# A change to a kernel

A Trainium2 kernel in raw Bass. Each change is traced through the code before it is run; then its result is given, and at the end why.

## The inputs

From the reference program:

~~~python
D_MODEL = 2048
BATCH = 1
SEQ = 256
DEPTH = 1
D_MIX = D_MODEL
SSM_WIDTH = D_MIX // 2
SSM_GROUP = 16
SSM_GROUPS = SSM_WIDTH // SSM_GROUP
SSM_STATE = 64
NSA_WIDTH = D_MIX - SSM_WIDTH
HEAD_DIM = 64
NSA_HEADS = NSA_WIDTH // HEAD_DIM
KV_HEADS = 4
Q_PER_KV = NSA_HEADS // KV_HEADS
KV_WIDTH = KV_HEADS * HEAD_DIM
CMP_BLOCK = 32
CMP_STRIDE = 16
CMP_HIDDEN = 256
SLC_BLOCK = 64
SLC_TOPK = 16
WINDOW = 512
Q_BLOCK = 128
SLC_Q_BLOCK = 64
REL_BUCKETS = 32
REL_MAX_DIST = 128
D_FF = 4 * D_MODEL
EPS = 1e-6
NEG = -1e30
FORCED_SCORE = 1e4
D_IN = SSM_WIDTH + NSA_WIDTH + 6 * KV_WIDTH + 3 * NSA_HEADS
kernel_name = "hymba_s5_nsa_hybrid_block"
~~~

The reference program's inputs, by name, type and shape:

~~~text
x: float32 [1, 256, 2048]
norm1_w: float32 [1, 2048]
w_in: float32 [1, 2048, 3632]
ssm_a_re: float32 [1, 64, 64]
ssm_a_im: float32 [1, 64, 64]
ssm_log_dt: float32 [1, 64]
ssm_b_re: float32 [1, 64, 64, 16]
ssm_b_im: float32 [1, 64, 64, 16]
ssm_c_re: float32 [1, 64, 16, 64]
ssm_c_im: float32 [1, 64, 16, 64]
ssm_d: float32 [1, 64, 16]
w_glu: float32 [1, 1024, 1024]
b_glu: float32 [1, 1024]
pe_ck: float32 [1, 32, 64]
w_ck1: float32 [1, 2048, 256]
w_ck2: float32 [1, 256, 64]
pe_cv: float32 [1, 32, 64]
w_cv1: float32 [1, 2048, 256]
w_cv2: float32 [1, 256, 64]
w_out: float32 [1, 2048, 2048]
norm2_w: float32 [1, 2048]
w_up: float32 [1, 2048, 8192]
w_down: float32 [1, 8192, 2048]
rel_table: float32 [32, 16]
norm_f_w: float32 [2048]
~~~

## The kernel

This version passes the check below. Parts that the changes do not touch are left out, as marked.

~~~python
import math
from contextlib import ExitStack
import numpy as np
import concourse.bass as bass
from concourse import mybir
SEQ, D = 256, 2048
TILES = SEQ // 128
KT = D // 128
HEADS, HD, KV = 16, 64, 4
D_IN = 3632
N_CMP, CMP_PAD = 15, 16
D_FF = 4 * D
FF_HALF = D_FF // 2
PAIRS, OCTETS = 32, 8
BUCKETS, MAX_DIST = 32, 128
EPS = 1e-6
NEG = -1e30
MAGIC = 12582912.0
TWO_PI_DOWN = 6.283185
INV_2PI = 1.0 / (2.0 * math.pi)
C1, C2 = 6.28125, 0.001934051513671875
C3 = 2.0 * math.pi - C1 - C2
PACK = {}
# ... lines 24 to 29 left out
PACK_W = _at
BIAS_W = 384
DIST_W = 768
def hybrid_layer(nc, x, w_in, w_glu, w_out, w_up, w_down, w_ck1, w_cv1, nf, params, bc, buckets, out):
    fp32, f32r = mybir.dt.float32, mybir.dt.float32r
    ACT, ALU, AX = mybir.ActivationFunctionType, mybir.AluOpType, mybir.AxisListType
    x_v = x.rearrange("(t p) n -> p t n", p=128)
    out_v = out.rearrange("(t p) n -> p t n", p=128)
    BIAS_PITCH = 128 * (BIAS_W + 1)
    bias_dram = nc.dram_tensor("bias_rows", [HEADS, BIAS_PITCH], fp32, kind="Internal").ap()
    IN_CHUNKS = [0, 1, 4, 2, 3, 5, 6]
    STREAM = []
    def four(kind, c):
        STREAM.extend((kind, c, g) for g in range(4))
# ... lines 44 to 50 left out
    for c in range(2):
        STREAM.extend(("glu", c, g) for g in range(2))
    OUT_ORDER = [(0, 0), (0, 1), (0, 2), (1, 0), (1, 1), (0, 3), (1, 2), (1, 3)]
    OUT_ORDER += [(c, g) for c in (2, 3) for g in range(4)]
    STREAM.extend(("out", c, g) for c, g in OUT_ORDER)
    out_end = [max(i for i, (c, _) in enumerate(OUT_ORDER) if c == cc) for cc in range(4)]
    N0 = len(STREAM)
    is_split = [k != "cmp" for k, _, _ in STREAM]
    split_no = [sum(is_split[:s]) for s in range(N0)]
    SP0 = sum(is_split)
# ... lines 61 to 63 left out
    SLOTS = 4
    def width(s):
        return KT * 48 if STREAM[s][0] == "gate" else 2048
    ctx = ExitStack()
    with ctx:
        BASE = 16512
        K = 1024
        def at(name, shape, dt, off):
            return nc.alloc_sbuf_tensor_at(name, shape, dt, offset=BASE + int(off * K))
        def sem(name):
            return ctx.enter_context(nc.semaphore(name))
# ... lines 75 to 77 left out
        AH = at("act_hi", [128, KT, 256], f32r, 48)
        AL = at("act_lo", [128, KT, 256], f32r, 64)
        X = at("x_rows", [128, TILES, D], fp32, 80)
# ... lines 81 to 87 left out
        BL = at("b_T", [128, OCTETS, 2, 128], fp32, 96)
        CL = at("c_blocks", [128, 2, PAIRS, 32], fp32, 104)
        CS = [at(f"cos_sin{i}", [128, 2, 2, 256], fp32, 112 + 4 * i) for i in range(2)]
# ... lines 91 to 101 left out
        flat = at("blocks_flat", [128, 2, KT, 64], fp32, 140)
        hidk = at("hidden_k", [128, 2, KV, 32], fp32, 156.25)
        hidv = at("hidden_v", [128, 2, KV, 4, 32], fp32, 148)
        o = 157.25
        def small(name, shape):
            nonlocal o
            n = 4 * int(np.prod(shape[1:]))
            n = (n + 31) // 32 * 32
            t = at(name, shape, fp32, o)
            o += n / K
            return t
# ... lines 113 to 123 left out
        BD = at("b_blocks", [128, 2, PAIRS, 32], fp32, 172)
        bias = at("bias_neg", [128, HEADS, 256], fp32, 164)
        biasc = at("bias_cmp_neg", [128, TILES, HEADS, CMP_PAD], fp32, 180)
        M = at("rot_prod", [128, 2, 2, 256], fp32, 182)
        W = at("rot_in", [128, 2, 256], fp32, 186)
        Z = [at(f"scan{i}", [128, 2, 256], fp32, 188 + 2 * i) for i in range(2)]
        N = [at(f"back_prod{i}", [128, 2, 2, 256], fp32, 192 + 4 * i) for i in range(2)]
        S = [at(f"state{i}", [128, 2, 256], fp32, 200 + 2 * i) for i in range(2)]
        ZH = at("z_hi", [128, OCTETS, 256], f32r, 182)
        ZL = at("z_lo", [128, OCTETS, 256], f32r, 190)
# ... lines 134 to 137 left out
        bprod = at("b_prod", [128, 4, PAIRS, 16], fp32, 184)
        st = at("ssm_stay", [128, 2, PAIRS], fp32, 206)
        spare = at("spare", [128, 3], fp32, 206.375)
        rs = at("row_stats", [128, 3, 2], fp32, 206.5)
        parts = at("row_parts", [128, TILES, 4], fp32, 206.625)
        MH = at("mlp_hi", [128, 32, 256], f32r, 96)
        ML = at("mlp_lo", [128, 32, 256], f32r, 128)
        RT = [at(f"relu{i}", [128, 4, 256], fp32, 164 + 4 * i) for i in range(2)]
        SQ = [at(f"squared{i}", [128, 4, 256], fp32, 172 + 4 * i) for i in range(2)]
        NF = at("norm_f", [128, D], fp32, 182)
        junk_mlp = at("junk_mlp", [128, 512], fp32, 164)
        def P(name):
            return par[:, PACK[name][0]:PACK[name][1]]
        ident = P("ident")
        tv = P("tv")
        G = [ctx.enter_context(nc.psum_tensor(f"gemm{i}", [128, 2, 512], fp32)) for i in range(2)]
        BU = [ctx.enter_context(nc.psum_tensor(f"bu{i}", [128, 2, 256], fp32)) for i in range(2)]
        OB = ctx.enter_context(nc.psum_tensor("o_bank", [128, 512], fp32))
        YB = ctx.enter_context(nc.psum_tensor("y_bank", [128, 512], fp32))
        hid_ps = OB[0:64, :]
        TB = [BU[0][:, :, :].rearrange("p a b -> p (a b)"), BU[1][:, :, :].rearrange("p a b -> p (a b)"),
# ... lines 159 to 161 left out
        YT = [OB[:, 0:256], YB[:, 0:256]]
# ... lines 163 to 165 left out
        hi_ready, lo_ready, piece_used = sem("hi_ready"), sem("lo_ready"), sem("piece_used")
# ... lines 167 to 171 left out
        ss_ready, std_ready, rinv_ready, diag_ready = (sem(n) for n in (
            "ss_ready", "std_ready", "rinv_ready", "diag_ready"))
        own_sums = sem("own_sums")
        sum_ready, root_loaded, gate_T = sem("sum_ready"), sem("root_loaded"), sem("gate_T")
        h_tr, h_hi, h_lo = sem("h_tr"), sem("h_hi"), sem("h_lo")
        u_ready, kc_ready, q_ready, gate_ready, kv_ready = (sem(n) for n in (
            "u_ready", "kc_ready", "q_ready", "gate_ready", "kv_ready"))
# ... lines 179 to 186 left out
        qk_done, lg_ready, exp_ready, pT_done, pT_out, pv_done = (sem(n) for n in (
            "qk_done", "lg_ready", "exp_ready", "pT_done", "pT_out", "pv_done"))
# ... lines 189 to 192 left out
        x_added = sem("x_added")
# ... lines 194 to 196 left out
        STEPS = []
# ... lines 198 to 216 left out
        PROD = [("in", c) for c in range(5)] + [("gate", 0), ("in", 5), ("in", 6)]
        prod_no = {p: i for i, p in enumerate(PROD)}
        AFTER = {("in", 0, 0): [("coef_trig", 0), ("coef", 0)], ("in", 0, 1): [("bias_c", 0), ("c_blocks", 0)],
                 ("in", 0, 2): [("b_blocks", 0)], ("in", 0, 3): [("tab", 0), ("b_T", 0)]}
        SLOT_END = {("in", 4, 0): [("hidden", 0), ("hid_T", 0)],
# ... lines 222 to 253 left out
        G0, O0 = first_piece[("glu", 0)], first_piece[("out", 0)]
        def split(s):
            STEPS.append(("split", s))
        AT_HEAD = dict(zip((2, 3, 4, 5, 9, 11, 14, 16, 17), range(G0, O0 + 5)))
# ... lines 258 to 280 left out
            for c, last in enumerate((3, 5)):
                if last <= h < last + 4:
                    STEPS.append((("glu_gate", "glu_mul", "glu_hi", "glu_lo")[h - last], c))
        for s in range(O0 + 5, O0 + 16):
            if s > O0 + 5:
                split(s)
            STEPS.append(("product", s))
            for c in range(3):
                late = 1 if c == 0 else 0
                if s - O0 == out_end[c] + 1 + late:
                    STEPS.append(("add", c))
                if s - O0 == out_end[c] + 2 + late:
                    STEPS.append(("sum", c))
        STEPS.extend([("mlp_split", 0), ("add", 3), ("root", 0), ("sum", 3)])
        EVAC = {0: (u_ready, 2), 1: (u_ready, 4), 2: (kc_ready, 4), 3: (q_ready, 2), 4: (q_ready, 4),
                5: (gate_ready, 1), 6: (kv_ready, 5), 7: (kv_ready, 10)}
        block = ctx.enter_context(nc.Block())
        def compress_layout(copy, b, half):
            v = b[64 * half:64 * half + 64, :, :].rearrange("p a (m t q) -> p (a m) t q", m=2, q=2)
            for par_ in range(2):
                copy(kcat[64 * par_:64 * par_ + 64, 0:1024].rearrange("p (k h t) -> p k h t", h=2, t=128)[:, :, half, :],
                     v[:, :, :, par_], kc_ready)
        def key_layout(copy, b, a, half):
            for to in range(2):
                copy(kdup[a][64 * to:64 * to + 64, half::2, :],
                     b[64 * half:64 * half + 64, 0, :].rearrange("p (m t) -> p m t", m=2), kv_ready)
# ... lines 307 to 312 left out
            def source(kind, c, g):
                if kind == "in":
                    n = IN_CHUNKS[c]
                    return w_in[g * 512:(g + 1) * 512, n * 512:(n + 1) * 512].rearrange("(k p) n -> p k n", p=128)
                if kind == "gate":
                    return w_in[:, 3584:D_IN].rearrange("(k p) n -> p k n", p=128)
                if kind == "cmp":
                    w = (w_ck1, w_cv1)[c]
                    return w[g * 1024:(g + 1) * 1024, :].rearrange("(k p) n -> p k n", p=128)
                w = w_glu if kind == "glu" else w_out
                return w[g * 512:(g + 1) * 512, c * 512:(c + 1) * 512].rearrange("(k p) n -> p k n", p=128)
            def load_piece(s):
                kind, c, g = STREAM[s]
                src = source(kind, c, g)
                if s >= SLOTS:
                    sp.wait_ge(piece_used, s - SLOTS + 1)
                n = src.shape[1] * src.shape[2]
                dst = raw[s % SLOTS][:, 0:n].rearrange("p (k n) -> p k n", n=src.shape[2])
                sp.dma_start(dst, src).then_inc(piece_in[s % SLOTS], 16)
# ... lines 332 to 397 left out
            def back_products(k):
                pool.wait_ge(ssm_scan, 2 * k + 2)
                if k == 0:
                    pool.wait_ge(bias_out, 16)
                    pool.wait_ge(bias_mm, 3)
                if k >= 2:
                    pool.wait_ge(ssm_state, 2 * (k - 1))
                cs = CS[(k // 2) % 2]
                for i in range(2):
                    pool.tensor_tensor(N[k % 2][:, i, :, :], Z[k % 2][:, :, :],
                                       cs[:, i, k % 2, :].unsqueeze(1).to_broadcast([128, 2, 256]),
                                       ALU.mult).then_inc(ssm_back, 1)
# ... lines 410 to 431 left out
        def _(act):
# ... lines 433 to 436 left out
            def square_sum(junk_, v, part):
                nc.scalar.activation(junk_, v, ACT.Square, accum_out=part).then_inc(ss_ready, 1)
            def load_root(n):
                nc.scalar.activation(spare[:, n:n + 1], eps_ap, ACT.Sqrt).then_inc(root_loaded, 1)
            def root(n):
                act.wait_ge(sum_ready, n + 1)
                nc.scalar.activation(rs[:, 1, :], rs[:, 0, :], ACT.Sqrt, scale=1.0 / D,
                                     bias=eps_ap).then_inc(std_ready, 1)
            def h_transposed(n, gain, pairs=range(KT // 2)):
                for kp in pairs:
                    act.wait_ge(h_tr, 8 * n + kp + 1)
                    for j in range(2):
                        k = 2 * kp + j
                        nc.scalar.activation(AH[:, k, :], TB[kp % 4][:, j * 256:(j + 1) * 256], ACT.Copy,
                                             scale=gain[:, k:k + 1]).then_inc(h_hi, 1)
            def split_hi(s, no, slot_value):
                slot = s % SLOTS
                act.wait_ge(piece_in[slot], slot_value)
                if no >= 2:
                    act.wait_ge(piece_used, used_before(no - 2))
                n = width(s)
                nc.scalar.activation(whi[no % 2][:, 0:n], raw[slot][:, 0:n], ACT.Copy).then_inc(hi_ready, 1)
            split_piece = [s for s in range(N0) if is_split[s]]
            def first_splits():
                split_hi(0, 0, 16)
                h_transposed(0, P("n1"), range(0, KT // 4))
                split_hi(1, 1, 16)
                h_transposed(0, P("n1"), range(KT // 4, KT // 2))
            def used_before(no):
                return split_piece[no] + 1
# ... lines 467 to 506 left out
            def act_copy(dst, src, signal):
                nc.scalar.activation(dst, src, ACT.Copy).then_inc(signal, 1)
            def table_trig(h):
                act.wait_ge(tab_work, 5 * h + 5)
                if h >= 2:
                    act.wait_ge(ssm_back, 4 * (h - 1))
                cs = CS[h % 2]
                nc.scalar.activation(cs[:, 1, :, :], turn[:, :, :], ACT.Sin, scale=TWO_PI_DOWN).then_inc(tab_trig, 1)
                nc.scalar.activation(whole[:, :, :], turn[:, :, :], ACT.Abs).then_inc(tab_trig, 1)
                act.wait_ge(tab_trig, 3 * h + 2)
                nc.scalar.activation(cs[:, 0, :, :], whole[:, :, :], ACT.Sin, scale=-TWO_PI_DOWN,
                                     bias=half_pi_ap).then_inc(tab_trig, 1)
            def mlp_split(i, base, j, per):
                s = base + j
                no = SP0 + (base - N0) + j
                slot = s % SLOTS
                act.wait_ge(piece_in[slot], i * (4 * per) + 16 * (s // SLOTS + 1))
                act.wait_ge(piece_used, i * per + (s - 1))
                nc.scalar.activation(whi[no % 2][:, :], raw[slot][:, :], ACT.Copy).then_inc(hi_ready, 1)
            for step, i in STEPS:
# ... lines 527 to 589 left out
                elif step == "glu_gate":
                    c = i
                    act.wait_ge(piece_used, G0 + 2 * c + 2)
                    for m in range(4):
                        n = 4 * c + m
                        nc.scalar.activation(mixv[c][:, m, :], G[1][:, m // 2, (m % 2) * 256:(m % 2 + 1) * 256],
                                             ACT.Sigmoid, bias=P("bglu")[:, n:n + 1]).then_inc(sg_ready, 1)
                elif step == "glu_hi":
                    c = i
                    act.wait_ge(mix_ready, c + 1)
                    nc.scalar.activation(AH[:, 4 * c:4 * c + 4, :], mixv[c][:, :, :], ACT.Copy).then_inc(mix_hi, 1)
                elif step == "yT":
                    act.wait_ge(pv_done, 2 * i + 2)
                    nc.scalar.activation(AH[:, 8 + i, :], YT[i % 2], ACT.Copy).then_inc(yt_hi, 1)
                elif step == "mlp_split":
                    mlp_split(0, N0, 0, 0)
                elif step == "root":
                    load_root(1)
                elif step == "sum":
                    for t in range(TILES):
                        act.wait_ge(x_added, 2 * i + t + 1)
                        act.wait_ge(ss_ready, 2 + 2 * i + t)
                        square_sum(junk[0][:, 0:512], X[:, t, 512 * i:512 * i + 512], parts[:, t, i:i + 1])
                elif step == "qk":
# ... lines 614 to 626 left out
                elif step == "pT":
                    act.wait_ge(pT_done, 2 * i + 1)
                    if i >= 2:
                        act.wait_ge(pv_done, i - 1)
                    nc.scalar.activation(pT[i % 2][:, 0, :], TB[0][:, 0:384], ACT.Copy).then_inc(pT_out, 1)
            root(1)
            h_transposed(1, P("n2"), range(0, KT // 4))
            mlp_split(0, N0, 1, 0)
            h_transposed(1, P("n2"), range(KT // 4, KT // 2))
            def last_sums(c):
                for t in range(TILES):
                    act.wait_ge(x_added, 16 + 2 * c + t + 1)
                    act.wait_ge(ss_ready, 10 + 2 * c + t)
                    square_sum(junk_mlp[:, :], X[:, t, 512 * c:512 * c + 512], parts[:, t, c:c + 1])
            def relu(i, f, c, per):
                act.wait_ge(piece_used, i * (4 * per) + (N0 + 64 * f + 4 * c + 4))
                if f or c > 0:
                    act.wait_ge(sq_ready, i * per + max(8 * f + c - 1, 1))
                nc.scalar.activation(RT[c % 2][:, :, :].rearrange("p m t -> p (m t)"),
                                     G[c % 2][:, :, :].rearrange("p a n -> p (a n)"),
                                     ACT.Relu).then_inc(relu_ready, 1)
            def squared_hi(i, f, c, per, dst):
                act.wait_ge(sq_ready, i * per + (8 * f + c + 1))
                if f and isinstance(i, int) and c == 0:
                    act.wait_ge(piece_used, N0 + 64)
                nc.scalar.activation(dst, SQ[c % 2][:, :, :], ACT.Copy).then_inc(mlp_hi, 1)
            for f in range(2):
                up0 = N0 + 64 * f
                for j in range(8):
                    if f or j >= 2:
                        mlp_split(0, up0, j, 0)
                    if j == 4:
                        nc_relu = relu(0, f, 0, 0)
                    if j == 5:
                        squared_hi(0, f, 0, 0, MH[:, 0:4, :])
                with act.Fori(0, 3) as i:
# ... lines 663 to 697 left out
        def _(dve):
            V = nc.vector
# ... lines 700 to 702 left out
            def link(ins):
                n[0] += 1
                ins.then_inc(coef_step, 1)
                dve.wait_ge(coef_step, n[0])
# ... lines 707 to 721 left out
            def row_scales(k, n_parts):
                V.tensor_reduce(out=rs[:, 0, :], in_=parts[:, :, 0:n_parts], axis=AX.X, op=ALU.add).then_inc(sum_ready, 1)
                dve.wait_ge(std_ready, k + 1)
                V.reciprocal(rs[:, 1, :], rs[:, 1, :]).then_inc(rinv_ready, 1)
                dve.wait_ge(rinv_ready, k + 1)
                if k < 2:
                    for t in range(TILES):
                        V.tensor_scalar(diag[:, t, :], ident, rs[:, 1, t:t + 1], None, ALU.mult).then_inc(diag_ready, 1)
            def h_transposed(k, gain, tiles=range(KT)):
                for kt in tiles:
                    kp = kt // 2
                    dve.wait_ge(h_hi, 16 * k + 2 * kp + 2)
                    V.scalar_tensor_tensor(out=AL[:, kt, :], in0=TB[kp % 4][:, (kt % 2) * 256:(kt % 2 + 1) * 256],
                                           scalar=gain[:, kt:kt + 1], in1=AH[:, kt, :].bitcast(fp32), op0=ALU.mult,
                                           op1=ALU.subtract).then_inc(h_lo, 1)
            for j in range(2):
                dve.wait_ge(x_in[2 * j + 1], 16)
                v = X[:, 1, 1024 * j:1024 * j + 1024]
                V.tensor_tensor_reduce(out=junk[1][:, :], in0=v, in1=v, scale=1.0, scalar=0.0,
                                       op0=ALU.mult, op1=ALU.add, accum_out=parts[:, 1, j:j + 1]).then_inc(own_sums, 1)
                dve.wait_ge(own_sums, j + 1)
            dve.wait_ge(ss_ready, 2)
# ... lines 744 to 762 left out
            def c_in_blocks():
                dve.wait_ge(zeroed, 4)
                dve.wait_ge(bc_in, 16)
                for half in range(2):
                    p = slice(64 * half, 64 * half + 64)
                    w = slice(16 * half, 16 * half + 16)
                    V.tensor_copy(CL[p, 0, :, w], bcr[p, 2, :, :]).then_inc(c_blocks, 1)
                    V.tensor_scalar(CL[p, 1, :, w], bcr[p, 3, :, :], -1.0, None, ALU.mult).then_inc(c_blocks, 1)
            def b_in_blocks():
                dve.wait_ge(b_prod, 4)
                for half in range(2):
                    p = slice(64 * half, 64 * half + 64)
                    w = slice(16 * half, 16 * half + 16)
                    V.tensor_tensor(BD[p, 0, :, w], bprod[p, 0, :, :], bprod[p, 1, :, :], ALU.subtract).then_inc(b_blocks, 1)
                    V.tensor_tensor(BD[p, 1, :, w], bprod[p, 2, :, :], bprod[p, 3, :, :], ALU.add).then_inc(b_blocks, 1)
            def split_lo(s, no):
                dve.wait_ge(hi_ready, no + 1)
                n = width(s)
                V.tensor_tensor(wlo[s % SLOTS][:, 0:n], raw[s % SLOTS][:, 0:n], whi[no % 2][:, 0:n].bitcast(fp32),
                                ALU.subtract).then_inc(lo_ready, 1)
# ... lines 783 to 807 left out
            def turned_states(k):
                dve.wait_ge(ssm_back, 2 * k + 2)
                if k >= 2:
                    dve.wait_ge(y_done, k - 1)
                b = N[k % 2]
                V.tensor_tensor(S[k % 2][:, 0, :], b[:, 0, 0, :], b[:, 1, 1, :], ALU.subtract).then_inc(ssm_state, 1)
                V.tensor_tensor(S[k % 2][:, 1, :], b[:, 0, 1, :], b[:, 1, 0, :], ALU.add).then_inc(ssm_state, 1)
            def octet_out(q):
                dve.wait_ge(y_done, 4 * q + 4)
                V.scalar_tensor_tensor(out=uT[:, q, :], in0=uT[:, q, :], scalar=P("d")[:, q:q + 1],
                                       in1=YB[:, (q % 2) * 256:(q % 2 + 1) * 256], op0=ALU.mult,
                                       op1=ALU.add).then_inc(y_out, 1)
            def dve_copy(dst, src, signal):
                V.tensor_copy(dst, src).then_inc(signal, 1)
            CM = [0]
            def cmp_link(ins):
                CM[0] += 1
                ins.then_inc(cmp_step, 1)
                dve.wait_ge(cmp_step, CM[0])
            def mlp_split(i, base, j, per):
                no = SP0 + (base - N0) + j
                dve.wait_ge(hi_ready, i * per + (no + 1))
                slot = (base + j) % SLOTS
                V.tensor_tensor(wlo[slot][:, :], raw[slot][:, :], whi[no % 2][:, :].bitcast(fp32),
                                ALU.subtract).then_inc(lo_ready, 1)
            TH = TILES * HEADS
            for step, i in STEPS:
# ... lines 835 to 932 left out
                elif step == "glu_lo":
                    dve.wait_ge(mix_hi, i + 1)
                    V.tensor_tensor(AL[:, 4 * i:4 * i + 4, :], mixv[i][:, :, :],
                                    AH[:, 4 * i:4 * i + 4, :].bitcast(fp32), ALU.subtract).then_inc(mix_lo, 1)
                elif step == "yT":
                    dve.wait_ge(yt_hi, i + 1)
                    V.tensor_tensor(AL[:, 8 + i, :], YT[i % 2], AH[:, 8 + i, :].bitcast(fp32),
                                    ALU.subtract).then_inc(yt_lo, 1)
                elif step == "mlp_split":
                    mlp_split(0, N0, 0, 0)
                elif step == "add":
                    dve.wait_ge(piece_used, O0 + out_end[i] + 1)
                    if i == 0:
                        for j in range(2):
                            dve.wait_ge(x_in[2 * j + 1], 32)
                    for t in range(TILES):
                        v = X[:, t, 512 * i:512 * i + 512]
                        V.tensor_tensor(v, v, G[(i + 1) % 2][:, t, :], ALU.add).then_inc(x_added, 1)
            dve.wait_ge(ss_ready, 2 + 8)
            row_scales(1, 4)
            h_transposed(1, P("n2"), range(0, KT // 2))
            mlp_split(0, N0, 1, 0)
            h_transposed(1, P("n2"), range(KT // 2, KT))
            def square(i, f, cc, per):
                dve.wait_ge(relu_ready, i * per + (8 * f + cc + 1))
                if f or cc > 0:
                    dve.wait_ge(mlp_lo, i * per + max(8 * f + cc - 1, 1))
                V.tensor_tensor(SQ[cc % 2][:, :, :], RT[cc % 2][:, :, :], RT[cc % 2][:, :, :],
                                ALU.mult).then_inc(sq_ready, 1)
            def squared_lo(i, f, cc, per, dst, hi):
                dve.wait_ge(mlp_hi, i * per + (8 * f + cc + 1))
                V.tensor_tensor(dst, SQ[cc % 2][:, :, :], hi.bitcast(fp32), ALU.subtract).then_inc(mlp_lo, 1)
            def down_rows(i, f, cc, per, cols):
                dve.wait_ge(piece_used, i * (8 * per) + (N0 + 64 * f + 32 + 8 * cc + 8))
                bank = G[cc % 2]
                for t in range(TILES):
                    v = X[:, t, cols]
                    V.tensor_tensor(v, v, bank[:, t, :], ALU.add).then_inc(x_added, 1)
            def gain_rows(cc):
                dve.wait_ge(nf_in, 16)
                for t in range(TILES):
                    dve.wait_ge(ss_ready, 10 + 2 * cc + t + 1)
                    v = X[:, t, 512 * cc:512 * cc + 512]
                    V.tensor_tensor(v, v, NF[:, 512 * cc:512 * cc + 512], ALU.mult).then_inc(gained, 1)
            for f in range(2):
                up0 = N0 + 64 * f
                for j in range(8):
                    if f or j >= 2:
                        mlp_split(0, up0, j, 0)
                    if j == 0 and f == 1:
                        down_rows(0, 0, 3, 0, slice(1536, 2048))
                    if j == 4:
                        square(0, f, 0, 0)
# ... lines 986 to 1021 left out
        def _(pe):
            T_ = nc.tensor
            def mm(o_, l, r, start, stop):
                return T_.matmul(o_, l, r, start=start, stop=stop, skip_group_check=True)
            def three(o_, wh, wl, ah, al, start, stop, stationary):
                if stationary:
                    mm(o_, wh, ah, start, False)
                    mm(o_, wh, al, False, False)
                    return mm(o_, wl, ah, False, stop)
                mm(o_, ah, wh, start, False)
                mm(o_, ah, wl, False, False)
                return mm(o_, al, wh, False, stop)
            def norm_transposes(n):
                for kp in range(KT // 2):
                    if kp == 0:
                        pe.wait_ge(diag_ready, 2 * n + 2)
                    if kp >= 4:
                        pe.wait_ge(h_lo, 16 * n + 2 * (kp - 3))
                    for j in range(2):
                        for t in range(TILES):
                            k = 2 * kp + j
                            last = mm(TB[kp % 4][:, j * 256 + t * 128:j * 256 + (t + 1) * 128],
                                      X[:, t, k * 128:(k + 1) * 128], diag[:, t, :], True, True)
                    last.then_inc(h_tr, 1)
            pe.wait_ge(oh_in, 16)
            pe.wait_ge(par_in, 16)
            table = oh[:, DIST_W + BIAS_W:]
            mm(G[0][0:HEADS, 0, 0:BIAS_W], table, oh[:, DIST_W:DIST_W + BIAS_W], True, True).then_inc(bias_mm, 1)
            def bias_tiles(t):
                for n in range(CMP_PAD):
                    at_ = 512 + 128 * t - 16 * n - 31 if n < N_CMP else 0
                    col = (t * CMP_PAD + n) * HEADS
                    last = mm(G[1][:, 1, col:col + HEADS], oh[:, at_:at_ + 128], table, True, True)
                last.then_inc(bias_mm, 1)
            bias_tiles(0)
            norm_transposes(0)
            bias_tiles(1)
            pe.wait_ge(bias_row_ready, 1)
            def weights_tiles(s, no, k0, b, tiles, start, stop):
                wh, wl = whi[no % 2], wlo[s % SLOTS]
                for k in range(4):
                    for m in tiles:
                        w = slice(512 * k + 128 * m, 512 * k + 128 * m + 128)
                        last = three(b[:, m // 2, (m % 2) * 256:(m % 2 + 1) * 256], wh[:, w], wl[:, w],
                                     AH[:, k0 + k, :], AL[:, k0 + k, :],
                                     start and k == 0 and m % 2 == 0, stop and k == 3, True)
                return last
            def row_tiles(s, no, ah, al, b, width, start, stop):
                wh, wl = whi[no % 2], wlo[s % SLOTS]
                for k in range(4):
                    for t in range(TILES):
                        w = slice(512 * k, 512 * k + 512) if width == 512 else slice(512 * k + 256, 512 * k + 512)
                        o_ = b[:, t, :] if width == 512 else b[:, 1, t * 256:(t + 1) * 256]
                        first = start and k == 0 and (width == 512 or t == 0)
                        last = three(o_, wh[:, w], wl[:, w], ah(k)[:, t * 128:(t + 1) * 128],
                                     al(k)[:, t * 128:(t + 1) * 128], first, stop and k == 3, False)
                return last
            for step, i in STEPS:
                if step == "product":
# ... lines 1081 to 1091 left out
                    if kind == "glu":
# ... lines 1093 to 1099 left out
                        for k in range(4):
                            for m in range(4):
                                w = slice(512 * k + 128 * m, 512 * k + 128 * m + 128)
                                last = three(G[1][:, m // 2, (m % 2) * 256:(m % 2 + 1) * 256], wh[:, w], wl[:, w],
                                             ZH[:, 4 * g + k, :], ZL[:, 4 * g + k, :],
                                             g == 0 and k == 0 and m % 2 == 0, g == 1 and k == 3, True)
                        last.then_inc(piece_used, 1)
                        continue
                    if kind == "out":
                        if c == 0 and g == 0:
                            pe.wait_ge(sg_ready, 8)
                            pe.wait_ge(mix_lo, 2)
                        if c == 1 and g == 0:
                            pe.wait_ge(lg_ready, 4 * HEADS)
                        if c >= 2 and g == 0:
                            pe.wait_ge(x_added, 2 * (c - 1))
                        if g >= 2:
                            pe.wait_ge(yt_lo, 4 * (g - 1))
                        pe.wait_ge(lo_ready, split_no[s] + 1)
                        row_tiles(s, split_no[s], lambda k: AH[:, 4 * g + k, :], lambda k: AL[:, 4 * g + k, :],
                                  G[(c + 1) % 2], 512, g == 0, g == 3).then_inc(piece_used, 1)
                        continue
                    g_no = prod_no[(kind, c)]
                    b = G[g_no % 2]
# ... lines 1124 to 1127 left out
                    if kind == "gate":
                        pe.wait_ge(lo_ready, split_no[s] + 1)
                        wh, wl = whi[split_no[s] % 2], wlo[s % SLOTS]
                        for k in range(KT):
                            w = slice(48 * k, 48 * k + 48)
                            last = three(b[0:48, 0, 0:256], wh[:, w], wl[:, w], AH[:, k, :], AL[:, k, :],
                                         k == 0, k == KT - 1, True)
                        last.then_inc(piece_used, 1)
                        continue
                    pe.wait_ge(lo_ready, split_no[s] + 1)
                    if g_no == 0:
                        pe.wait_ge(h_lo, 4 * g + 4)
                    no = split_no[s]
                    if c in (5, 6):
# ... lines 1142 to 1144 left out
                    else:
                        last = weights_tiles(s, no, 4 * g, b, range(4), g == 0, g == 3)
                    last.then_inc(piece_used, 1)
                elif step == "b_T":
                    pe.wait_ge(b_blocks, 4)
                    for r in range(2):
                        for j in range(2):
# ... lines 1152 to 1246 left out
                elif step == "pv":
                    h, v, pair = i, i // 4, i // 2
                    y = YT[pair % 2]
                    if h % 2 == 0:
# ... lines 1251 to 1257 left out
                        mm(y, vblk[:, v, 128 * (pair % 2):128 * (pair % 2) + 128],
                           pcT[:, v, :, :].rearrange("p t q -> p (t q)"), True, False)
                    pe.wait_ge(pT_out, 2 * h + 2)
                    o_ = y[64 * (h % 2):64 * (h % 2) + 64, :]
                    for a in range(2):
                        cols = slice(v * HD, (v + 1) * HD)
                        mm(o_, vrow[a][:, 0, cols], pT[h % 2][:, a, 0:256], False, False)
                        last = mm(o_[:, 128:256], vrow[a][:, 1, cols], pT[h % 2][:, a, 256:384], False,
                                  a == 1 and h % 2 == 1)
                    last.then_inc(pv_done, 1)
            norm_transposes(1)
            for f in range(2):
                up0 = N0 + 64 * f
                sp0 = SP0 + 64 * f
                def up_chunk(i, c, per):
                    for g in range(4):
                        j = 4 * c + g
                        pe.wait_ge(lo_ready, i * (4 * per) + (sp0 + j + 1))
                        if f == 0 and c == 0 and per == 0:
                            pe.wait_ge(h_lo, 16 + 4 * g + 4)
                        weights_tiles(up0 + j, sp0 + j, 4 * g, G[c % 2], range(4), g == 0, g == 3).then_inc(piece_used, 1)
                for c in range(2):
                    if f:
                        pe.wait_ge(x_added, 8 + 8 * f - 2 + 2 * c)
                    up_chunk(0, c, 0)
                with pe.Fori(0, 3) as i:
# ... lines 1284 to 1286 left out
                def down_chunk(i, c, per, last_up):
                    for g in range(8):
                        j = 32 + 8 * c + g
                        pe.wait_ge(lo_ready, i * (8 * per) + (sp0 + j + 1))
                        if last_up and g == 7:
                            pe.wait_ge(mlp_lo, 8 * f + 8)
                        row_tiles(up0 + j, sp0 + j, lambda k: MH[:, 4 * g + k, :], lambda k: ML[:, 4 * g + k, :],
                                  G[c % 2], 512, g == 0, g == 7).then_inc(piece_used, 1)
                for c in range(2):
                    pe.wait_ge(relu_ready, 8 * f + 7 + c)
                    if c == 0:
                        pe.wait_ge(mlp_lo, 8 * f + 7)
                    down_chunk(0, c, 0, c == 0)
                for c in range(2):
                    pe.wait_ge(x_added, 8 + 8 * f + 2 * c + 2)
                    down_chunk(0, 2 + c, 0, False)
COEF_N = 25
def _buckets():
    dist = np.arange(0, SEQ)
    exact = BUCKETS // 2
    large = exact + (np.log(np.maximum(dist, 1).astype(np.float32) / exact)
                     / np.float32(math.log(MAX_DIST / exact)) * (BUCKETS - exact)).astype(np.int32)
    b = np.where(dist < exact, dist, np.minimum(large, BUCKETS - 1))
    hot = np.zeros((BUCKETS + 1, DIST_W + BIAS_W), np.float32)
    for m in range(DIST_W):
        hot[b[m - 512] if m >= 512 else BUCKETS, m] = 1.0
    for j in range(BIAS_W):
        hot[b[255 - j] if j <= 255 else BUCKETS, DIST_W + j] = 1.0
    return hot
def kernel(**inputs):
# ... lines 1317 to 1319 left out
    def pairs(v):
        v = v.reshape(PAIRS, 2, 64, *v.shape[2:])
        return np.moveaxis(v, 0, 2).reshape(128, PAIRS, *v.shape[3:])
    def columns(v):
        return v.reshape(-1, 128).T
    group, state = a["ssm_a_re"].shape[1:]
    rows = np.arange(128)[:, None]
    parts = {
        "n1": columns(a["norm1_w"][0]), "n2": columns(a["norm2_w"][0]),
        "are": pairs(a["ssm_a_re"][0]), "aim": pairs(a["ssm_a_im"][0]),
        "ldt": pairs(np.broadcast_to(a["ssm_log_dt"][0][:, None], (group, state))),
        "d": columns(a["ssm_d"][0].reshape(-1)), "bglu": columns(a["b_glu"][0]),
        "pek": columns(a["pe_ck"][0].reshape(-1)), "pev": columns(a["pe_cv"][0].reshape(-1)),
# ... lines 1333 to 1350 left out
    for name, v in arrays.items():
        feed["in_" + name] = np.ascontiguousarray(v)
        args.append(nc.dram_tensor("in_" + name, v.shape, mybir.dt.float32, kind="ExternalInput").ap())
    out = nc.dram_tensor("out_0", (SEQ, D), mybir.dt.float32, kind="ExternalOutput").ap()
# ... lines 1355 to 1358 left out
~~~

## The check

Each version is built for the chip and then run in the instruction-level simulator with its race detector on. The run must end, and the outputs must be finite and agree with the reference within bounds. A version can fail by a data race, a semaphore race, a deadlock, NaN or inf, wrong values, a read of memory that it has not written, or a refusal by the build. The simulator fills memory that was never written with NaN and refuses most reads of bytes that still belong to an earlier tile. The race detector takes semaphore waits and drains, with what follows from them, as order. Queue order serves between TensorE's matmuls and transposes, except in the row-tile case below; on another engine it does not order a compute instruction's write after an earlier compute instruction's read, whatever the distance. It also counts as data races, when nothing orders them, two engines on one PSUM bank and 32-partition quadrant, reads included; two matmuls from different row tiles of one tiling mode into one bank and quadrant; and two Pool instructions in which different Q7 cores both read or both write the same 16 partitions, the cores being counted from each operand's start partition. A wait on an engine's compute instruction covers its earlier compute instructions. Most reads of SBUF or PSUM bytes last written under another tensor's name are refused, padding included.

## Change 1, to the kernel above

~~~diff
--- before.py
+++ after.py
@@ -51,9 +51,11 @@
     for c in range(2):
         STREAM.extend(("glu", c, g) for g in range(2))
     OUT_ORDER = [(0, 0), (0, 1), (0, 2), (1, 0), (1, 1), (0, 3), (1, 2), (1, 3)]
-    OUT_ORDER += [(c, g) for c in (2, 3) for g in range(4)]
+    OUT_ORDER += [(2, g) for g in range(4)] + [(3, g) for g in (2, 3, 0, 1)]
     STREAM.extend(("out", c, g) for c, g in OUT_ORDER)
     out_end = [max(i for i, (c, _) in enumerate(OUT_ORDER) if c == cc) for cc in range(4)]
+    out_first = [next(g for c, g in OUT_ORDER if c == cc) for cc in range(4)]
+    out_last = [[g for c, g in OUT_ORDER if c == cc][-1] for cc in range(4)]
     N0 = len(STREAM)
     is_split = [k != "cmp" for k, _, _ in STREAM]
     split_no = [sum(is_split[:s]) for s in range(N0)]
@@ -102,6 +104,9 @@
         flat = at("blocks_flat", [128, 2, KT, 64], fp32, 140)
         hidk = at("hidden_k", [128, 2, KV, 32], fp32, 156.25)
         hidv = at("hidden_v", [128, 2, KV, 4, 32], fp32, 148)
+        H2 = [at("h2_hi", [128, 8, 256], f32r, 190), at("h2_lo", [128, 8, 256], f32r, 198)]
+        def h2(part, k):
+            return H2[part][:, k, :] if k < 8 else (AH, AL)[part][:, k, :]
         o = 157.25
         def small(name, shape):
             nonlocal o
@@ -138,8 +143,8 @@
         bprod = at("b_prod", [128, 4, PAIRS, 16], fp32, 184)
         st = at("ssm_stay", [128, 2, PAIRS], fp32, 206)
         spare = at("spare", [128, 3], fp32, 206.375)
-        rs = at("row_stats", [128, 3, 2], fp32, 206.5)
-        parts = at("row_parts", [128, TILES, 4], fp32, 206.625)
+        rs = at("row_stats", [128, 4, 2], fp32, 206.5)
+        parts = at("row_parts", [128, TILES, 4], fp32, 206.75)
         MH = at("mlp_hi", [128, 32, 256], f32r, 96)
         ML = at("mlp_lo", [128, 32, 256], f32r, 128)
         RT = [at(f"relu{i}", [128, 4, 256], fp32, 164 + 4 * i) for i in range(2)]
@@ -172,7 +177,8 @@
         ss_ready, std_ready, rinv_ready, diag_ready = (sem(n) for n in (
             "ss_ready", "std_ready", "rinv_ready", "diag_ready"))
         own_sums = sem("own_sums")
-        sum_ready, root_loaded, gate_T = sem("sum_ready"), sem("root_loaded"), sem("gate_T")
+        sum_ready, root_loaded, gate_T, rinv_squared = (sem(n) for n in (
+            "sum_ready", "root_loaded", "gate_T", "rinv_squared"))
         h_tr, h_hi, h_lo = sem("h_tr"), sem("h_hi"), sem("h_lo")
         u_ready, kc_ready, q_ready, gate_ready, kv_ready = (sem(n) for n in (
             "u_ready", "kc_ready", "q_ready", "gate_ready", "kv_ready"))
@@ -281,17 +287,21 @@
             for c, last in enumerate((3, 5)):
                 if last <= h < last + 4:
                     STEPS.append((("glu_gate", "glu_mul", "glu_hi", "glu_lo")[h - last], c))
+        X_T_OUT = [8, 9, 14]
         for s in range(O0 + 5, O0 + 16):
             if s > O0 + 5:
                 split(s)
+            if s - O0 in X_T_OUT:
+                STEPS.append(("x_T_out", X_T_OUT.index(s - O0)))
             STEPS.append(("product", s))
             for c in range(3):
                 late = 1 if c == 0 else 0
                 if s - O0 == out_end[c] + 1 + late:
                     STEPS.append(("add", c))
+                    STEPS.append(("x_T", c))
                 if s - O0 == out_end[c] + 2 + late:
                     STEPS.append(("sum", c))
-        STEPS.extend([("mlp_split", 0), ("add", 3), ("root", 0), ("sum", 3)])
+        STEPS.extend([("mlp_split", 0), ("add", 3), ("mlp_split", 1), ("x_T_out", 3), ("root", 0), ("sum", 3)])
         EVAC = {0: (u_ready, 2), 1: (u_ready, 4), 2: (kc_ready, 4), 3: (q_ready, 2), 4: (q_ready, 4),
                 5: (gate_ready, 1), 6: (kv_ready, 5), 7: (kv_ready, 10)}
         block = ctx.enter_context(nc.Block())
@@ -602,7 +612,16 @@
                     act.wait_ge(pv_done, 2 * i + 2)
                     nc.scalar.activation(AH[:, 8 + i, :], YT[i % 2], ACT.Copy).then_inc(yt_hi, 1)
                 elif step == "mlp_split":
-                    mlp_split(0, N0, 0, 0)
+                    mlp_split(0, N0, i, 0)
+                elif step == "x_T_out":
+                    for kp in range(2 * i, 2 * i + 2):
+                        act.wait_ge(h_tr, 8 + kp + 1)
+                        if i == 2:
+                            act.wait_ge(piece_used, O0 + 14)
+                        for j in range(2):
+                            k = 2 * kp + j
+                            nc.scalar.activation(h2(0, k), TB[kp % 4][:, j * 256:(j + 1) * 256], ACT.Copy,
+                                                 scale=P("n2")[:, k:k + 1]).then_inc(h_hi, 1)
                 elif step == "root":
                     load_root(1)
                 elif step == "sum":
@@ -629,10 +648,6 @@
                     if i >= 2:
                         act.wait_ge(pv_done, i - 1)
                     nc.scalar.activation(pT[i % 2][:, 0, :], TB[0][:, 0:384], ACT.Copy).then_inc(pT_out, 1)
-            root(1)
-            h_transposed(1, P("n2"), range(0, KT // 4))
-            mlp_split(0, N0, 1, 0)
-            h_transposed(1, P("n2"), range(KT // 4, KT // 2))
             def last_sums(c):
                 for t in range(TILES):
                     act.wait_ge(x_added, 16 + 2 * c + t + 1)
@@ -643,7 +658,7 @@
                 if f or c > 0:
                     act.wait_ge(sq_ready, i * per + max(8 * f + c - 1, 1))
                 nc.scalar.activation(RT[c % 2][:, :, :].rearrange("p m t -> p (m t)"),
-                                     G[c % 2][:, :, :].rearrange("p a n -> p (a n)"),
+                                     G[(c + 1) % 2][:, :, :].rearrange("p a n -> p (a n)"),
                                      ACT.Relu).then_inc(relu_ready, 1)
             def squared_hi(i, f, c, per, dst):
                 act.wait_ge(sq_ready, i * per + (8 * f + c + 1))
@@ -655,8 +670,10 @@
                 for j in range(8):
                     if f or j >= 2:
                         mlp_split(0, up0, j, 0)
+                    if f == 0 and j == 2:
+                        root(1)
                     if j == 4:
-                        nc_relu = relu(0, f, 0, 0)
+                        relu(0, f, 0, 0)
                     if j == 5:
                         squared_hi(0, f, 0, 0, MH[:, 0:4, :])
                 with act.Fori(0, 3) as i:
@@ -724,7 +741,9 @@
                 dve.wait_ge(std_ready, k + 1)
                 V.reciprocal(rs[:, 1, :], rs[:, 1, :]).then_inc(rinv_ready, 1)
                 dve.wait_ge(rinv_ready, k + 1)
-                if k < 2:
+                if k == 1:
+                    V.tensor_tensor(rs[:, 3, :], rs[:, 1, :], rs[:, 1, :], ALU.mult).then_inc(rinv_squared, 1)
+                if k == 0:
                     for t in range(TILES):
                         V.tensor_scalar(diag[:, t, :], ident, rs[:, 1, t:t + 1], None, ALU.mult).then_inc(diag_ready, 1)
             def h_transposed(k, gain, tiles=range(KT)):
@@ -939,7 +958,14 @@
                     V.tensor_tensor(AL[:, 8 + i, :], YT[i % 2], AH[:, 8 + i, :].bitcast(fp32),
                                     ALU.subtract).then_inc(yt_lo, 1)
                 elif step == "mlp_split":
-                    mlp_split(0, N0, 0, 0)
+                    mlp_split(0, N0, i, 0)
+                elif step == "x_T_out":
+                    for k in range(4 * i, 4 * i + 4):
+                        kp = k // 2
+                        dve.wait_ge(h_hi, 16 + 2 * kp + 2)
+                        V.scalar_tensor_tensor(out=h2(1, k), in0=TB[kp % 4][:, (k % 2) * 256:(k % 2 + 1) * 256],
+                                               scalar=P("n2")[:, k:k + 1], in1=h2(0, k).bitcast(fp32), op0=ALU.mult,
+                                               op1=ALU.subtract).then_inc(h_lo, 1)
                 elif step == "add":
                     dve.wait_ge(piece_used, O0 + out_end[i] + 1)
                     if i == 0:
@@ -948,11 +974,6 @@
                     for t in range(TILES):
                         v = X[:, t, 512 * i:512 * i + 512]
                         V.tensor_tensor(v, v, G[(i + 1) % 2][:, t, :], ALU.add).then_inc(x_added, 1)
-            dve.wait_ge(ss_ready, 2 + 8)
-            row_scales(1, 4)
-            h_transposed(1, P("n2"), range(0, KT // 2))
-            mlp_split(0, N0, 1, 0)
-            h_transposed(1, P("n2"), range(KT // 2, KT))
             def square(i, f, cc, per):
                 dve.wait_ge(relu_ready, i * per + (8 * f + cc + 1))
                 if f or cc > 0:
@@ -964,10 +985,13 @@
                 V.tensor_tensor(dst, SQ[cc % 2][:, :, :], hi.bitcast(fp32), ALU.subtract).then_inc(mlp_lo, 1)
             def down_rows(i, f, cc, per, cols):
                 dve.wait_ge(piece_used, i * (8 * per) + (N0 + 64 * f + 32 + 8 * cc + 8))
-                bank = G[cc % 2]
+                if f == 0 and cc == 0:
+                    dve.wait_ge(rinv_squared, 1)
+                bank = G[(cc + 1) % 2]
                 for t in range(TILES):
                     v = X[:, t, cols]
-                    V.tensor_tensor(v, v, bank[:, t, :], ALU.add).then_inc(x_added, 1)
+                    V.scalar_tensor_tensor(out=v, in0=bank[:, t, :], scalar=rs[:, 3, t:t + 1], in1=v,
+                                           op0=ALU.mult, op1=ALU.add).then_inc(x_added, 1)
             def gain_rows(cc):
                 dve.wait_ge(nf_in, 16)
                 for t in range(TILES):
@@ -979,6 +1003,9 @@
                 for j in range(8):
                     if f or j >= 2:
                         mlp_split(0, up0, j, 0)
+                    if j == 2 and f == 0:
+                        dve.wait_ge(ss_ready, 2 + 8)
+                        row_scales(1, 4)
                     if j == 0 and f == 1:
                         down_rows(0, 0, 3, 0, slice(1536, 2048))
                     if j == 4:
@@ -1031,17 +1058,30 @@
                 mm(o_, ah, wh, start, False)
                 mm(o_, ah, wl, False, False)
                 return mm(o_, al, wh, False, stop)
-            def norm_transposes(n):
+            def norm_transposes():
                 for kp in range(KT // 2):
                     if kp == 0:
-                        pe.wait_ge(diag_ready, 2 * n + 2)
+                        pe.wait_ge(diag_ready, 2)
                     if kp >= 4:
-                        pe.wait_ge(h_lo, 16 * n + 2 * (kp - 3))
+                        pe.wait_ge(h_lo, 2 * (kp - 3))
                     for j in range(2):
                         for t in range(TILES):
                             k = 2 * kp + j
                             last = mm(TB[kp % 4][:, j * 256 + t * 128:j * 256 + (t + 1) * 128],
                                       X[:, t, k * 128:(k + 1) * 128], diag[:, t, :], True, True)
+                    last.then_inc(h_tr, 1)
+            def turn_x(c):
+                pe.wait_ge(x_added, 2 * c + 2)
+                for kp in range(2 * c, 2 * c + 2):
+                    if c == 0:
+                        pe.wait_ge(pT_out, 2 * HEADS)
+                    if kp >= 4:
+                        pe.wait_ge(h_lo, 16 + 2 * (kp - 3))
+                    for j in range(2):
+                        for t in range(TILES):
+                            k = 2 * kp + j
+                            last = T_.transpose(TB[kp % 4][:, j * 256 + t * 128:j * 256 + (t + 1) * 128],
+                                                X[:, t, k * 128:(k + 1) * 128], ident)
                     last.then_inc(h_tr, 1)
             pe.wait_ge(oh_in, 16)
             pe.wait_ge(par_in, 16)
@@ -1054,16 +1094,16 @@
                     last = mm(G[1][:, 1, col:col + HEADS], oh[:, at_:at_ + 128], table, True, True)
                 last.then_inc(bias_mm, 1)
             bias_tiles(0)
-            norm_transposes(0)
+            norm_transposes()
             bias_tiles(1)
             pe.wait_ge(bias_row_ready, 1)
-            def weights_tiles(s, no, k0, b, tiles, start, stop):
+            def weights_tiles(s, no, k0, b, tiles, start, stop, moving=lambda part, k: (AH, AL)[part][:, k, :]):
                 wh, wl = whi[no % 2], wlo[s % SLOTS]
                 for k in range(4):
                     for m in tiles:
                         w = slice(512 * k + 128 * m, 512 * k + 128 * m + 128)
                         last = three(b[:, m // 2, (m % 2) * 256:(m % 2 + 1) * 256], wh[:, w], wl[:, w],
-                                     AH[:, k0 + k, :], AL[:, k0 + k, :],
+                                     moving(0, k0 + k), moving(1, k0 + k),
                                      start and k == 0 and m % 2 == 0, stop and k == 3, True)
                 return last
             def row_tiles(s, no, ah, al, b, width, start, stop):
@@ -1111,13 +1151,13 @@
                             pe.wait_ge(mix_lo, 2)
                         if c == 1 and g == 0:
                             pe.wait_ge(lg_ready, 4 * HEADS)
-                        if c >= 2 and g == 0:
+                        if c >= 2 and g == out_first[c]:
                             pe.wait_ge(x_added, 2 * (c - 1))
                         if g >= 2:
                             pe.wait_ge(yt_lo, 4 * (g - 1))
                         pe.wait_ge(lo_ready, split_no[s] + 1)
                         row_tiles(s, split_no[s], lambda k: AH[:, 4 * g + k, :], lambda k: AL[:, 4 * g + k, :],
-                                  G[(c + 1) % 2], 512, g == 0, g == 3).then_inc(piece_used, 1)
+                                  G[(c + 1) % 2], 512, g == out_first[c], g == out_last[c]).then_inc(piece_used, 1)
                         continue
                     g_no = prod_no[(kind, c)]
                     b = G[g_no % 2]
@@ -1145,6 +1185,8 @@
                     else:
                         last = weights_tiles(s, no, 4 * g, b, range(4), g == 0, g == 3)
                     last.then_inc(piece_used, 1)
+                elif step == "x_T":
+                    turn_x(i)
                 elif step == "b_T":
                     pe.wait_ge(b_blocks, 4)
                     for r in range(2):
@@ -1265,7 +1307,6 @@
                         last = mm(o_[:, 128:256], vrow[a][:, 1, cols], pT[h % 2][:, a, 256:384], False,
                                   a == 1 and h % 2 == 1)
                     last.then_inc(pv_done, 1)
-            norm_transposes(1)
             for f in range(2):
                 up0 = N0 + 64 * f
                 sp0 = SP0 + 64 * f
@@ -1275,7 +1316,10 @@
                         pe.wait_ge(lo_ready, i * (4 * per) + (sp0 + j + 1))
                         if f == 0 and c == 0 and per == 0:
                             pe.wait_ge(h_lo, 16 + 4 * g + 4)
-                        weights_tiles(up0 + j, sp0 + j, 4 * g, G[c % 2], range(4), g == 0, g == 3).then_inc(piece_used, 1)
+                        weights_tiles(up0 + j, sp0 + j, 4 * g, G[(c + 1) % 2], range(4), g == 0, g == 3,
+                                      h2).then_inc(piece_used, 1)
+                        if f == 0 and c == 0 and per == 0 and g == 0:
+                            turn_x(3)
                 for c in range(2):
                     if f:
                         pe.wait_ge(x_added, 8 + 8 * f - 2 + 2 * c)
@@ -1291,7 +1335,7 @@
                         if last_up and g == 7:
                             pe.wait_ge(mlp_lo, 8 * f + 8)
                         row_tiles(up0 + j, sp0 + j, lambda k: MH[:, 4 * g + k, :], lambda k: ML[:, 4 * g + k, :],
-                                  G[c % 2], 512, g == 0, g == 7).then_inc(piece_used, 1)
+                                  G[(c + 1) % 2], 512, g == 0, g == 7).then_inc(piece_used, 1)
                 for c in range(2):
                     pe.wait_ge(relu_ready, 8 * f + 7 + c)
                     if c == 0:
~~~

### Trace

1. Hunks in order.
- `OUT_ORDER`: chunk 3 takes g = 2, 3, 0, 1. `out_first` and `out_last` are added.
- `H2` at 190 and 198, with `h2(part, k)` giving `H2` for k < 8 and `AH`/`AL` above.
- `rs` grows to four rows; `parts` moves to 206.75.
- Semaphore `rinv_squared` is added.
- STEPS gains `x_T`, `x_T_out` and `("mlp_split", 1)`.
- ACT and DVE gain `x_T_out`; their second normalized transposition goes. `root(1)` and `row_scales(1, 4)` move to j == 2 of the first up half.
- The MLP flips its `G` parity in `relu`, `down_rows`, `up_chunk` and `down_chunk`.
- `down_rows` multiplies by `rs[:, 3, t]`.
- PE gains `turn_x`, `weights_tiles` gains `moving`, and the out product uses `out_first`/`out_last`.

2. Space. `H2[0]` is 8·256·4 = 8192 bytes, 190 to 198; `H2[1]` is 198 to 206. `NF` ends at 190 and `st` begins at 206. `rs` is 32 bytes from 206.5, ending at 206.53125; `parts` is 32 bytes at 206.75. The end is 16512 + 211712 + 32 = 228256 bytes, under 229376. Lines 134 to 137 and 81 to 87 place tensors that are not printed, so a full overlap list cannot be formed.

3. The step order. `out_end` is 5, 7, 11, 15. The tail runs: product 7, add 0, x_T 0; split 8, x_T_out 0, product 8, sum 0, add 1, x_T 1; split 9, x_T_out 1, product 9, sum 1; up to product 12, add 2, x_T 2; split 13, product 13, sum 2; split 14, x_T_out 2, product 14; split 15, product 15; mlp_split 0, add 3, mlp_split 1, x_T_out 3, root, sum 3. Every x_T precedes its x_T_out, except the last, whose `turn_x(3)` sits in `up_chunk` after g == 0.

4. Can this order deadlock? For c = 0 PE waits `x_added` 2; DVE's add 0 waits `piece_used` O0+6, met by product 5. For c = 1, add 1 needs product 7, and x_T 1 stands after product 8. For c = 2, add 2 needs product 11. ACT's x_T_out 2 waits `piece_used, O0 + 14`, that is products through O0+13. Product 13 needs split 13, issued earlier. For c = 3, DVE's add 3 needs O0+16, product 15. Up piece 0 needs mlp_split 0 and `h_lo` 20, both ready, then `turn_x(3)` gets `x_added` 8. ACT's mlp_split 1 waits `piece_used` N0, all outs. No cycle.

5. PSUM reuse of `TB`. `turn_x(0)` writes TB[0] and TB[1] after `pT_out` 32, the value the last pv step requires. `turn_x(1)` writes TB[2] and TB[3], whose defining lines are left out; with `YT` being OB and YB, are their readers finished? Product 7 has g = 3 and waited `yt_lo` 8, all eight pairs, and precedes x_T 1 on PE. For kp 4 the wait is `h_lo` 18, the low parts of k 0 and 1, which DVE makes after ACT's high parts. kp 5, 6, 7 wait 20, 22, 24. DVE enters bank kp only at `h_hi` 16+2kp+2, after both ACT reads of it. ACT and DVE never share the bank.

6. `G` parity. Out chunk 2 is in G[1], chunk 3 in G[0]. Up chunk 0 now writes G[1]: add 2 must have read it, and `turn_x(2)` waited `x_added` 6. Up chunk 1 writes G[0], read by add 3; `turn_x(3)` waited 8. While add 3 reads G[0], up piece 0 writes G[1], another pair of banks. Down chunk 0 follows up chunk 6 in parity, as before, guarded by `relu_ready` 7. For f = 1, c = 0 waits `x_added` 14, covering down chunk 2 in the same bank. The loops' unseen callers (lines 1284 to 1286, 663 to 697, 986 to 1021) cannot be checked line by line, but the printed helpers carry the bank.

7. Accumulation of chunk 3. First piece g = 2 starts with `g == out_first[c]`, and g = 1 stops. Chunks 0 to 2 have first 0 and last 3, unchanged. The `x_added` 4 wait for G[0] moved with it to g = 2. Had it stayed at g == 0, two pieces would have written before it, though behind the `x_added` 4 wait of `turn_x(1)`; it did not stay.

8. Overwriting `AH`/`AL`. x_T_out 2 writes k = 8 to 11, the operands of g = 2; x_T_out 3 writes k = 12 to 15, those of g = 3. Both last reads are pieces O0+12 and O0+13, and `piece_used` O0+14 covers both. DVE writes `AL` only after `h_hi` from ACT, which stands behind that wait. k < 8 goes to `H2`, leaving `AH` 0 to 7 for g = 0 and 1.

9. Old users of 190 to 206. Printed ones are `ZL`, `N`, `S`, `Z`, `bprod`. PE's glu reads of `ZL` precede x_T 0 on PE, and ACT writes only after `h_tr` 9. DVE work before add 0 is covered by `x_added`. ACT's own earlier reads are covered through `hi_ready`, `lo_ready` and PE's wait. Could `junk[0]`, written by the interleaved sums, lie there? Its address is left out, so this stays open. During the MLP the printed tensors (`RT`, `SQ`, `NF`, `MH`, `ML`) all avoid 190 to 206.

10. Operands. `T_.transpose` takes fp32 `X` and `ident` into fp32 PSUM; the Trainium skill's PSUM page says a transpose writes its input dtype uncast, which matches here. Nothing accumulates in those banks. `turn_x(c)` reads columns 512c to 512c+511, exactly those add c wrote. `scalar_tensor_tensor` in `down_rows` has one PSUM tensor input, an SBUF tensor and a [128, 1] scalar, all from partition 0.

11. Is the delayed normalization right? The diagonal previously multiplied each token by r before the up product. Relu of r·z with r > 0, squared, is r² times relu(z)². The down product keeps tokens on partitions, so `rs[:, 3, t:t + 1]` scales the right row. Gain n2 is still applied per feature by ACT and DVE. Both f halves go through `down_rows`.

12. Statistics. ACT runs sum 3 before j = 2, so DVE's `ss_ready` 10 is met. DVE issues the reduce, ACT's `root(1)` waits `sum_ready` 2, DVE waits `std_ready` 2, reciprocal, waits `rinv_ready` 2, then squares. ACT issues split j = 2 first and DVE consumes it first, so neither blocks the other. ACT's overwrite of `rs[:, 1]` follows DVE's old reads through `sum_ready`. The first `down_rows` waits `rinv_squared` 1; later calls are behind it. `diag_ready` now ends at 2, and the printed waits ask for only 2.

13. Removed waits. The old `diag_ready` 4 and `h_lo` 16n waits vanish with their users. `up_chunk` asks `h_lo` 20, 24, 28, 32: g = 1 needs x_T_out 1, g = 2 x_T_out 2, g = 3 x_T_out 3, which runs after `turn_x(3)`, placed before g = 1. Totals of `h_tr`, `h_hi` and `h_lo` stay 16, 32, 32.

14. Weighing. No fault appears in the printed lines. The riskiest new access is the ACT write of `AH` 8 to 11 while chunk 3 is still running; `act.wait_ge(piece_used, O0 + 14)` closes it. The remaining doubt is the unprinted placement around 190 to 206. The forecast is that the version passes.

Verdict before the run: it passes the check (chance of passing: 82 in 100).

### Result

The version passed the check.

## Why change 1 passed

A near version deadlocked:

~~~text
DeadlockException: Deadlock detected!
simulate(): machine quiescent with 17 timeline(s) still parked — deadlock:
  core 0 I-1480: parked on SemWait { wait: SyncWait { sync_type: semaphore, id: 133, ant_name: Some("sum_ready"), wait_mode: sem_ge_imm, wait_value: Some(2), wait_reg: None }, receive_overhead_ns: 8 }
  core 0 I-3069: parked on SemWait { wait: SyncWait { sync_type: semaphore, id: 112, ant_name: Some("hi_ready"), wait_mode: sem_ge_imm, wait_value: Some(52), wait_reg: None }, receive_overhead_ns: 7 }
[cut]
~~~

From that version to this one:

~~~diff
--- before.py
+++ after.py
@@ -649,5 +649,4 @@
                         act.wait_ge(pv_done, i - 1)
                     nc.scalar.activation(pT[i % 2][:, 0, :], TB[0][:, 0:384], ACT.Copy).then_inc(pT_out, 1)
-            root(1)
             def last_sums(c):
                 for t in range(TILES):
@@ -672,6 +671,8 @@
                     if f or j >= 2:
                         mlp_split(0, up0, j, 0)
+                    if f == 0 and j == 2:
+                        root(1)
                     if j == 4:
-                        nc_relu = relu(0, f, 0, 0)
+                        relu(0, f, 0, 0)
                     if j == 5:
                         squared_hi(0, f, 0, 0, MH[:, 0:4, :])
~~~

Delayed normalization makes ACT and DVE wait on each other in the early MLP, and their order on each queue decides whether that ends. DVE reaches `row_scales(1, 4)` only at `if j == 2 and f == 0:`, after its own `mlp_split(0, up0, j, 0)` for j = 2, which waits `hi_ready` at no + 1. ACT's `root(n)` waits `sum_ready` at n + 1 = 2, which only `row_scales(1, 4)` raises.

In the passing version ACT issues the j = 2 split first, then `root(1)` under `if f == 0 and j == 2:`. So `hi_ready` rises, DVE passes its split, reduces, and releases ACT.

In the near version `root(1)` stood before the loop. The message shows a wait on `sum_ready` for 2, which is ACT's `root(1)`, and one on `hi_ready` for 52, likely DVE's j = 2 split. The printed products give 28 "in", 1 "gate", 4 "glu" and 16 "out" pieces, so SP0 = 49 and 49 + 2 + 1 = 52. ACT would raise 52 only after `root(1)`: a cycle. The edit of `nc_relu` is inert.

The rule comes from the code and the message: an instruction behind a wait on one engine's stream cannot release the engine which that wait needs.

The trace in hindsight. The forecast was right. Step 12 decided it: "ACT issues split j = 2 first and DVE consumes it first" is exactly the order that the near version lacks. Step 4's "No cycle" stops before this pair, and step 14 names the `AH` overwrite as riskiest, while the near failure lay in the pair of step 12. The recounted numbers hold: 228256 bytes, `out_end` 5, 7, 11, 15, `h_lo` 18 to 24 and 20 to 32, `x_added` 14, and totals 16, 32, 32. 

Steps 5, 6 and 9 rested partly on left-out lines (the `TB` definition, loop callers, the place of `junk[0]`). The pass settles in the simulator the doubt over 190 to 206; it settles nothing for a chip.

To carry over. When a computation shared by two engines is delayed into a pipelined loop, place both halves against the same loop trip. Check that neither engine's wait stands ahead of the instruction which the other needs in order to reach its increment.
